# A change to a kernel

A Trainium2 kernel in raw Bass. Each change is traced through the code before it is run; then its result is given, and at the end why.

## The inputs

From the reference program:

~~~python
D_MODEL = 1024
BATCH = 1
SEQ = 256
DEPTH = 1
POOL_GROUPS = 4
POOL_WINDOWS = (2, 4, 8, 16)
POOL_GROUP_W = 128
POOL_W = POOL_GROUPS * POOL_GROUP_W
POOL_OUT_GROUP_W = D_MODEL // POOL_GROUPS
ATTN_HEADS = 16
HEAD_DIM = 64
ATTN_W = ATTN_HEADS * HEAD_DIM
Q_BLOCK = 128
N_BRANCH = 2
IN_W = POOL_W + 3 * ATTN_W + ATTN_HEADS + N_BRANCH * D_MODEL
PEER_HEADS = 8
N_KEYS = 128
N_EXPERTS = N_KEYS * N_KEYS
PEER_HALF = 128
PEER_KEY_DIM = 2 * PEER_HALF
PEER_TOPK = 16
TOK_CHUNK = 128
N_MOD = 6
EPS = 1e-6
NEG_INF = -1e30
DEPTH_2 = 2
N_A_LAYERS = DEPTH_2 // 2
N_B_LAYERS = DEPTH_2 - N_A_LAYERS
D_FF = 2816
RWKV_HEAD = 64
RWKV_HEADS = D_MODEL // RWKV_HEAD
LORA_DECAY = 64
LORA_AAA = 64
LORA_GATE = 160
RWKV_LN_EPS = 64e-5
N_SHIFT_MIX = 6
DIFF_HEAD = 64
DIFF_HEADS = D_MODEL // (2 * DIFF_HEAD)
DIFF_V_HEAD = 2 * DIFF_HEAD
NORM_EPS = 1e-6
SUBLN_EPS = 1e-5
_drawn_inputs = setup_inputs
def setup_inputs(seed=0):
    out = dict(first_inputs(seed))
    for name, value in second_inputs(seed + 1).items():
        if name != "x":
            out[name + "_2"] = value
    return out
def setup_inputs(seed=0):
    import zlib
    import numpy as np
    out = dict(_drawn_inputs(seed))
    spreads = {}
    factors = {'norm1_g': 3.675,
     'pool_scale': 4.824,
     'norm2_g': 8.656,
     'ffn_norm_2': 3.25,
     'mix_norm_2': 4.357,
     'rwkv_w1_2': 7.176,
     'rwkv_w2_2': 6.918,
     'rwkv_a0_2': 4.648,
     'rwkv_k_k_2': 64.0,
     'rwkv_k_a_2': 8.0,
     'rwkv_ln_g_2': 64.0,
     'rwkv_ln_b_2': 64.0,
     'kv_norm_2': 44.414,
     'k_norm_2': 52.389,
     'diff_q_norm_2': 64.0,
     'diff_subln_2': 64.0,
     'diff_lambda_2': 3.587}
    for name, (base, spread) in spreads.items():
        noise = np.random.default_rng([zlib.crc32(name.encode()), seed]).standard_normal(out[name].shape)
        drawn = base * np.exp(spread * noise) if base else spread * noise
        out[name] = __import__('jax').numpy.asarray(drawn.astype(out[name].dtype))
    for name, factor in factors.items():
        out[name] = (out[name] * factor).astype(out[name].dtype)
    return out
~~~

## The kernel

This version passes the check below. Parts that the changes do not touch are left out, as marked.

~~~python
import math
from contextlib import ExitStack
import concourse.bass as bass
from concourse import mybir
F32 = mybir.dt.float32
F32R = mybir.dt.float32r
U32 = mybir.dt.uint32
I32 = mybir.dt.int32
ALU = mybir.AluOpType
ACT = mybir.ActivationFunctionType
AXX = mybir.AxisListType.X
P = 128
D = 1024
T = 256
KT = D // P
TT = T // P
WRING = 3
SLOTW = 2048
CW = SLOTW // KT
# ... lines 20 to 34 left out
BASE, NSLOTS = {}, 0
for _name, _count in PHASES:
    BASE[_name] = NSLOTS
# ... lines 38 to 49 left out
        self.engine, self.done, self.count = engine, done, 0
# ... lines 51 to 56 left out
def build_program(nc, A, out):
    ctx = ExitStack()
    with ctx:
# ... lines 60 to 62 left out
        def S(name):
            if name not in sems:
                sems[name] = ctx.enter_context(nc.semaphore(name))
            return sems[name]
# ... lines 67 to 70 left out
        hf = sb("hf", [P, KT, T])
        hh = sb("hh", [P, KT, T], F32R)
        hl = sb("hl", [P, KT, T], F32R)
# ... lines 74 to 77 left out
        ident = sb("ident", [P, P])
# ... lines 79 to 89 left out
        bank = [ctx.enter_context(nc.psum_tensor(f"bank{i}", [P, 512], F32)) for i in range(8)]
# ... lines 91 to 157 left out
        def load_slot(sp, n, i, src):
            if not (isinstance(n, int) and n < WRING):
                sp.wait_ge(S("w_lo"), n - (WRING - 1))
# ... lines 161 to 185 left out
        def ffn_sp(sp, f):
            base = BASE[f"ffn{f}"]
            w_in = A["ffn_w_in_2"][f // 2, f % 2].rearrange("(k p) c -> p k c", p=P)
            w_out = A["ffn_w_out_2"][f // 2, f % 2].rearrange("(a p) d -> p a d", p=P)
# ... lines 190 to 203 left out
        def split_hi(act, n, i, loaded):
            act.wait_ge(S(f"w_loaded{i}"), loaded)
            if not (isinstance(n, int) and n < WRING):
                act.wait_ge(S("slot_done"), n - (WRING - 1))
            act.activation(w_hi[i][:, :], w_raw[i][:, :], ACT.Copy).then_inc(S("w_hi"), 1)
        def split_lo(dve, n, i):
            dve.wait_ge(S("w_hi"), n + 1)
            dve.tensor_tensor(w_lo[i][:, :], w_raw[i][:, :], w_hi[i][:, :].bitcast(F32), ALU.subtract)\
               .then_inc(S("w_lo"), 1)
        class HiStream:
            def __init__(self, act):
                self.act, self.next = act, 0
            def upto(self, n):
                while self.next <= min(n, NSLOTS - 1):
                    m = self.next
                    split_hi(self.act, m, m % WRING, 16 * (m // WRING + 1))
                    self.next += 1
        class LoStream:
            def __init__(self, dve):
                self.dve, self.next = dve, 0
            def upto(self, n):
# ... lines 225 to 231 stand in the diff
            pe.wait_ge(S("w_lo"), n + 1)
# ... lines 233 to 238 stand in the diff
                            lhs, rhs = wp[:, k, part * P:(part + 1) * P], ap[:, k, :]
                        else:
                            lhs, rhs = ap[:, k, part * P:(part + 1) * P], wp[:, k, :]
                        mm = pe.matmul(b[:, part * CW:(part + 1) * CW], lhs, rhs, start=(k == 0 and m == 0),
                                       stop=(k == KT - 1 and m == 2))
            mm.then_inc(S("slot_done"), 1)
# ... lines 245 to 248 left out
        def norm_parts(n):
            if n in (0, 2):
                parts = [[(tt, slice(0, D))] for tt in range(TT)]
            elif n in (1, 4, 8):
# ... lines 253 to 256 left out
        def norm_squares(act, n):
            seen = [0] * TT
            for ready, pieces in norm_parts(n):
                if n > 0:
                    act.wait_ge(S("x_ready"), ready)
# ... lines 262 to 266 left out
        def norm_act(act, n, hi):
            if n > 0:
                norm_squares(act, n)
            if n in SPLIT:
                for kp in range(4):
                    act.wait_ge(S("norm_hf"), 4 * n + kp + 1)
                    act.activation(hh[:, 2 * kp:2 * kp + 2, :], hf[:, 2 * kp:2 * kp + 2, :], ACT.Copy)\
                       .then_inc(S("norm_hh"), 1)
# ... lines 275 to 287 left out
        def keep_warm(pe, products, b=2):
            for _ in range(products):
                pe.matmul(bank[b][:, 0:T], ident[:, :], ones[:, :], start=True, stop=True)
        def norm_pe(pe, n):
            ready = norm_parts(n)
            if n == 0:
                pe.wait_ge(S("x_loaded"), 16)
            for kp in range(4):
                if n > 0:
                    pe.wait_ge(S("x_ready"), ready[kp][0] if len(ready[0][1]) > 1 else XREADY[n])
                for k in (2 * kp, 2 * kp + 1):
                    for tt in range(TT):
                        mm = pe.transpose(bank[4 + kp][:, (k % 2) * T + tt * P:(k % 2) * T + (tt + 1) * P],
                                          x[:, tt, k * P:(k + 1) * P], ident[:, :])
                mm.then_inc(S("norm_tr"), 1)
            pe.wait_ge(S("norm_rstd"), n + 1)
            for tt in range(TT):
                mm = pe.matmul(bank[3][:, tt * P:(tt + 1) * P], stat[:, 4 + tt:5 + tt].to_broadcast([P, P]), ident[:, :],
# ... lines 306 to 312 stand in the diff
            dve.wait_ge(S("norm_row"), n + 1)
            for kp in range(4):
                dve.wait_ge(S("norm_tr"), 4 * n + kp + 1)
                if scale is None:
                    dve.tensor_tensor(hf[:, 2 * kp:2 * kp + 2, :], bank[4 + kp][:, :].rearrange("p (a t) -> p a t", a=2),
                                      norm_row.unsqueeze(1).to_broadcast([P, 2, T]), ALU.mult)\
                       .then_inc(S("norm_scaled"), 1)
                    continue
                for k in (2 * kp, 2 * kp + 1):
                    src = bank[4 + kp][:, (k % 2) * T:(k % 2 + 1) * T]
                    v = dve.scalar_tensor_tensor(out=hf[:, k, :], in0=src, scalar=scale(k), in1=norm_row,
                                                 op0=ALU.mult, op1=ALU.mult)
                v.then_inc(S("norm_hf"), 1)
            if n > 0:
                norm_rest(dve, n)
        def norm_modulate(dve, n):
            dve.wait_ge(S("mod_dve"), MOD_DVE[f"scale{n}"])
            for kp in range(4):
# ... lines 331 to 334 left out
                v.then_inc(S("norm_hf"), 1)
        def norm_split(dve, n):
            for half in range(2):
                dve.wait_ge(S("norm_hh"), 4 * SPLIT.index(n) + 2 * half + 2)
                k0 = 4 * half
                dve.tensor_tensor(hl[:, k0:k0 + 4, :], hf[:, k0:k0 + 4, :], hh[:, k0:k0 + 4, :].bitcast(F32),
                                  ALU.subtract).then_inc(S("act_split"), 1)
        def norm_rest(dve, n):
            if n < 2:
                norm_modulate(dve, n)
            if n in SPLIT:
                norm_split(dve, n)
        SPLIT = [0, 1, 2, 4, 5, 6, 7, 8]
# ... lines 348 to 369 stand in the diff
                                           ap[:, k, :], start=(k == 0 and m == 0), stop=(k == KT - 1 and m == 2))
                mm.then_inc(S("slot_done"), 1)
            def down(n, i, r, first, last):
                pe.wait_ge(S("w_lo"), n + 1)
                pe.wait_ge(S("ffn_act"), i + (FTILES * f + 1))
                wh = w_hi[r][:, :].rearrange("p (a d) -> p a d", a=2)
                wl = w_lo[r][:, :].rearrange("p (a d) -> p a d", a=2)
                for tt in range(TT):
                    for half in range(2):
                        for a in range(2):
                            rows = slice(a * T + tt * P, a * T + (tt + 1) * P)
                            for m, (ap, wp) in enumerate(((act_hi, wh), (act_lo, wh), (act_hi, wl))):
                                mm = pe.matmul(bank[4 + 2 * tt + half][:, :], ap[:, rows],
                                               wp[:, a, half * 512:(half + 1) * 512],
                                               start=(first and a == 0 and m == 0), stop=(last and a == 1 and m == 2))
                mm.then_inc(S("slot_done"), 1)
            def step(i, first):
                n = i * 3 + (base + 2)
# ... lines 388 to 394 stand in the diff
                step(i, False)
            down(base + 32, FTILES - 1, (base + 32) % WRING, False, True)
        def ffn_act(act, f, hi):
            base = BASE[f"ffn{f}"]
            norm_act(act, {0: 2, 1: 4, 2: 6, 3: 8}[f], hi)
            hi.upto(base + 1)
            def silu(i, n):
# ... lines 402 to 404 left out
                act.activation(silu_g, bank[2][:, :], ACT.Silu).then_inc(S("ffn_silu"), 1)
            def act_round(i, n):
                act.wait_ge(S("ffn_mult"), i + (FTILES * f + 1))
                act.wait_ge(S("slot_done"), n)
                act.activation(act_hi[:, :], act_f, ACT.Copy).then_inc(S("ffn_act_hi"), 1)
# ... lines 410 to 431 left out
        def ffn_dve(dve, f, lo):
# ... lines 433 to 436 left out
            def mult(i, n):
                dve.wait_ge(S("ffn_silu"), i + (FTILES * f + 1))
# ... lines 439 to 468 left out
            for tt in range(TT):
                for half in range(2):
                    part = x[:, tt, half * 512:(half + 1) * 512]
# ... lines 472 to 548 left out
        def setup_pe(pe):
            pe.wait_ge(S("consts"), CONSTS["ident"])
            pe.wait_ge(S("c_loaded"), 16)
            pe.transpose(bank[4][:, 0:KT], c_rows, ident[0:KT, 0:KT]).then_inc(S("setup_tr"), 1)
# ... lines 553 to 605 left out
            return o
        WIN = BASE["w_in"]
# ... lines 608 to 617 stand in the diff
                    mod_turn_pe(pe, (n - 1) // 8)
                if n == WIN + 1:
                    for k in range(KT):
                        mm = pe.matmul(bank[2][0:HEADS, 0:T], w_f[:, k, :], hf[:, k, :], start=(k == 0),
# ... lines 622 to 625 left out
            for g in range(4):
                for half in range(2):
                    mm = pe.matmul(bank[4 + g][:, half * T:(half + 1) * T], w_pool[:, g, half * P:(half + 1) * P],
# ... lines 629 to 632 left out
            for b in range(2):
                pe.wait_ge(S(f"proj_free{b}"), projection_number(U0) // 2)
# ... lines 635 to 656 left out
            def values(h):
                po = DH * (h % 2)
                pe.wait_ge(S("att_pT"), h + 1)
                if h % 2 == 0 and h >= 4:
                    pe.wait_ge(S("att_out"), h // 2 - 1)
# ... lines 662 to 666 left out
            for h in range(HEADS + 4):
                if h < HEADS:
                    scores(h)
                if h < 3:
                    keep_warm(pe, 3, 7)
                if 3 <= h <= HEADS + 2:
# ... lines 673 to 682 stand in the diff
            o = Order(act, S("act_order"))
            act.wait_ge(S("forget_z"), 1)
# ... lines 685 to 690 left out
            act.activation(mask_r, amask[:, :], ACT.Copy).then_inc(S("att_consts"), 1)
            act.wait_ge(S("consts"), CONSTS["ident"])
            act.activation(ident_r, ident[:, :], ACT.Copy).then_inc(S("att_consts"), 1)
            act.wait_ge(S("cumf"), 2)
            act.activation(negf_hi, negf, ACT.Copy).then_inc(S("att_consts"), 1)
        def block1_gate_out(act, n):
            j = n - WIN
            if Q0 <= n < K0:
                b, free = evac_ready(act, n)
                act.activation(qT[:, 2 * j:2 * j + 2, :], b[:, :], ACT.Copy, scale=DH ** -0.5).then_inc(free, 1)
# ... lines 701 to 706 left out
        def block1_act(act, hi):
# ... lines 708 to 712 left out
            for n in range(WIN, WIN + 22):
                hi.upto(n + 2)
                if n == WIN + 3:
                    forget_softplus(act)
                block1_gate_out(act, n)
            def exps(h):
# ... lines 719 to 721 left out
                for qt in range(TT):
                    keys = slice(P * qt, P * qt + P * (qt + 1))
# ... lines 724 to 726 left out
            def copy_out(h):
                act.wait_ge(S("att_turned"), h + 1)
# ... lines 729 to 742 stand in the diff
        def forget_sums(dve, o):
            dve.wait_ge(S("forget_logits"), 1)
# ... lines 745 to 748 left out
            o(dve.tensor_tensor(logf, logf, ftmp, ALU.subtract))
# ... lines 750 to 754 left out
            dve.tensor_tensor(negf_lo, negf, negf_hi.bitcast(F32), ALU.subtract).then_inc(S("att_consts"), 1)
# ... lines 756 to 777 left out
        def block1_dve(dve, lo, o):
# ... lines 779 to 811 left out
            def gate(k):
                dve.wait_ge(S("att_pv"), 2 * k + 2)
                dve.tensor_tensor(hf[:, k, :], bank[6 + k % 2][:, 0:T], gb[:, k, :], ALU.mult).then_inc(S("att_gated"), 1)
                dve.wait_ge(S("att_gated"), k + 1)
                dve.tensor_tensor(hf[:, k, :], hf[:, k, :], ga[:, k, :], ALU.add).then_inc(S("att_out"), 1)
            for h in range(HEADS + 6):
                if h < HEADS:
                    row_max(h)
                if 1 <= h <= HEADS:
# ... lines 821 to 829 stand in the diff
            src = upool
            for b, free in ((projection_number(U0) % 2, projection_number(U0) // 2 + 1),
                            (projection_number(U0 + 1) % 2, projection_number(U0 + 1) // 2 + 1)):
# ... lines 833 to 840 left out
            for g, w in enumerate(POOL_WINDOWS):
                s = win[:, g % 2, g, :]
                dve.scalar_tensor_tensor(out=pooled[:, g, 16:T], in0=s[:, 16:T], scalar=1.0 / w, in1=upool[:, g, 16:T],
                                         op0=ALU.mult, op1=ALU.subtract)
                o(dve.tensor_tensor(s[:, 0:16], s[:, 0:16], inv_count[:, g, :], ALU.mult))
            o.wait()
            for g in range(4):
# ... lines 848 to 853 stand in the diff
                lo.upto(base + j + 2)
                b, free = evac_ready(dve, base + j)
                two = b[:, :].rearrange("p (a t) -> p a t", a=TT)
                part = x[:, :, j * CW:(j + 1) * CW]
                if gate_bc is not None:
                    dve.tensor_tensor(tmp[:, j % 2], two, gate_bc[:, j * CW:(j + 1) * CW].unsqueeze(1)
                                      .to_broadcast([P, TT, CW]), ALU.mult).then_inc(free, 1)
                    dve.wait_ge(free, projection_number(base + j) // 2 + 1)
                    dve.tensor_tensor(part, part, tmp[:, j % 2], ALU.add).then_inc(S("x_ready"), 1)
                else:
                    dve.tensor_tensor(part, part, two, ALU.add).then_inc(free, 1)
                    dve.wait_ge(free, projection_number(base + j) // 2 + 1)
                    dve.sem_inc(S("x_ready"), 1)
        QRY = BASE["query"]
# ... lines 868 to 899 left out
        def unit_columns(u):
            return slice(u * TOPK, (u + 1) * TOPK)
        EARLY_HEADS = 4
        V0_DONE = P + LAG
        def keys_pe(pe):
            pe.wait_ge(S("keys"), 16)
            for g in range(4):
                for j in range(4):
                    mm = pe.transpose(bank[4 + g][:, j * P:(j + 1) * P], keys_rows[:, 4 * g + j, :], ident[:, :])
                mm.then_inc(S("keys_tr"), 1)
# ... lines 910 to 924 stand in the diff
                    pe.wait_ge(S("key_scores_read"), h - 1)
                for tt in range(TT):
                    for i in range(2):
                        c = (tt * 2 + i) * P
                        mm = pe.matmul(bank[2 + h % 2][:, c:c + P], query[:, h % 2, i, tt * P:(tt + 1) * P],
# ... lines 930 to 936 stand in the diff
            for i in range(STEPS):
                unit, at = divmod(i, TOPK)
                if at == 4 and unit < PEER_HEADS - EARLY_HEADS:
                    project(pe, QRY + unit + EARLY_HEADS, hh, hl, "F")
                if at == 9 and unit <= PEER_HEADS - EARLY_HEADS:
                    key_scores(unit + EARLY_HEADS - 1)
                if i >= LAG:
# ... lines 944 to 947 left out
                    for half in range(2):
                        mm = pe.matmul(bank[4 + 2 * tt + half][:, :], diag[:, turn % RROWS, :],
                                       ring_rows[turn % RROWS][:, half * 512:(half + 1) * 512],
                                       start=(r % P == 0), stop=True, skip_group_check=True)
                    mm.then_inc(S(f"row_used{turn % RROWS}"), 1)
        def keys_act(act):
            for g in range(4):
                act.wait_ge(S("keys_tr"), g + 1)
                act.activation(keysT[:, 4 * g:4 * g + 4, :], bank[4 + g][:, :], ACT.Copy).then_inc(S("keysT"), 1)
        def peer_act(act, hi):
            norm_act(act, 1, hi)
            for tt in range(TT):
                for half in range(2):
                    act.wait_ge(S("h2tok_tr"), 2 * tt + half + 1)
                    act.activation(h2tok[:, tt, half * 512:(half + 1) * 512], bank[4 + 2 * tt + half][:, :], ACT.Copy)\
                       .then_inc(S("h2tok"), 1)
            def query_out(h):
# ... lines 965 to 967 left out
                act.activation(query[:, h % 2], b[:, :], ACT.Copy).then_inc(S("query"), 1)
# ... lines 969 to 1044 left out
        def top16(dve, o, values, tops, indices):
            n = range(len(values))
            for b in range(2):
                part = slice(8 * b, 8 * b + 8)
# ... lines 1049 to 1100 left out
        def peer_dve(dve, lo, o):
# ... lines 1102 to 1117 left out
            def add_experts(tt):
                row_consumed(dve, v_turn(tt * P + P - 1))
                for half in range(2):
                    part = slice(half * 512, (half + 1) * 512)
# ... lines 1122 to 1156 left out
        RKV = BASE["rkv"]
        dx, gate_fm = fm(bigs(0)), fm(bigs(0))
        mixed = [fm(bigs(1)), fm(bigs(2))]
        rT, kkT, keyT, vrw, sig, aT = fm(bigs(3)), fm(bigs(1)), fm(bigs(4)), tm(bigs(5)), fm(bigs(6)), fm(bigs(7))
        scratch, kk_squares, growth = fm(bigs(2)), fm(aux[:, 0:SLOTW]), fm(aux[:, 2 * SLOTW:3 * SLOTW])
# ... lines 1162 to 1228 left out
        def head_sums_pe(pe, i, squares):
            pe.wait_ge(S("head_squares"), 4 * (i + 1))
            for k in range(KT):
                half, i = k // 4, k % 4
# ... lines 1233 to 1251 left out
        def head_scale_dve(dve, i, values, gain):
            for kp in range(4):
                dve.wait_ge(S("head_spread"), 4 * i + kp + 1)
                part = values[:, 2 * kp:2 * kp + 2, :]
                dve.scalar_tensor_tensor(out=part, in0=part, scalar=gain, in1=bank[4 + kp][:, :]
                                         .rearrange("p (a t) -> p a t", a=2), op0=ALU.mult, op1=ALU.mult)\
# ... lines 1258 to 1274 stand in the diff
                                   start=(k == 0), stop=(k == KT - 1))
            mm.then_inc(S("lora_mid"), 1)
            for m in range(3):
                pe.wait_ge(S("lora_act"), m + 1)
                for kp in range(4):
# ... lines 1280 to 1282 left out
                    for k in (2 * kp, 2 * kp + 1):
                        o_ = bank[4 + q % 2][:, (k % 2) * T:(k % 2 + 1) * T]
                        cols = slice(k * P, (k + 1) * P)
# ... lines 1286 to 1291 left out
            pe.wait_ge(S("act_split"), SPLITS["mix_k"])
            for n in range(RKV + 4, RKV + 8):
                project(pe, n, hh, hl, "F")
            pe.wait_ge(S("act_split"), SPLITS["mix_v"])
# ... lines 1296 to 1319 left out
            for b in range(2):
                pe.wait_ge(S(f"proj_free{b}"), (projection_number(RKV + 12) + 1 - b) // 2)
# ... lines 1322 to 1326 left out
            keep_warm(pe, 26)
            pe.wait_ge(S("mix_normed"), 1)
            pe.wait_ge(S("bonus_v"), 1)
            for kp in range(4):
                for b, src in ((4 + kp, y_tok), (kp, bigs(5))):
                    for k in (2 * kp, 2 * kp + 1):
                        for tt in range(TT):
# ... lines 1334 to 1344 stand in the diff
            xin, u = vecs[g]
            if st > 0 or pr > 0:
# ... lines 1347 to 1351 left out
            tok = slice(tt * P, (tt + 1) * P)
            for i in range(4):
                h, k = 8 * qq + 2 * i + g, 4 * qq + i
                ch = slice(g * DH, (g + 1) * DH)
# ... lines 1356 to 1425 left out
        def wkv_dve(dve):
# ... lines 1427 to 1430 left out
            for pr, (tt, qq) in enumerate(PAIRS):
                for st in range(STAGES):
                    for g in range(2):
# ... lines 1434 to 1458 left out
                        elif st == 6:
                            dve.tensor_copy(mDt, b[1])
                            v = dve.tensor_tensor(heads(mK), heads(b[3]), each(up_incl), ALU.mult)
                        elif st == 7:
                            dve.tensor_tensor(heads(mD2t), heads(b[3]), each(up_incl), ALU.mult)
                            v = dve.tensor_tensor(u, u, b[1][:, 0:T], ALU.add)
                        elif st in (8, 9):
# ... lines 1466 to 1470 left out
                        v.then_inc(S("wkv_dve"), 1)
# ... lines 1472 to 1481 stand in the diff
                act.activation(rT[:, 2 * j:2 * j + 2, :], b[:, :], ACT.Copy).then_inc(free, 1)
# ... lines 1483 to 1485 left out
            act.activation(mid_a, bank[3][LORA:2 * LORA, 0:T], ACT.Copy).then_inc(S("lora_act"), 1)
            mix_hi(1, 5)
# ... lines 1488 to 1490 left out
            for q in range(12):
# ... lines 1492 to 1498 stand in the diff
                        a = act.activation(gate_fm[:, k, :], src, ACT.Copy)
# ... lines 1500 to 1502 left out
                if q == 3:
                    hi.upto(RKV + 6)
            act.wait_ge(S("act_split"), SPLITS["mix_k"])
            for j in range(4):
                hi.upto(RKV + 4 + j + 2)
                b, free = evac_ready(act, RKV + 4 + j)
                act.activation(keyT[:, 2 * j:2 * j + 2, :], b[:, :], ACT.Copy)
                for k in (2 * j, 2 * j + 1):
                    src = b[:, (k % 2) * T:(k % 2 + 1) * T]
                    act.activation(kkT[:, k, :], src, ACT.Copy, scale=col("k_k", k))
# ... lines 1513 to 1519 left out
            act.wait_ge(S("act_split"), SPLITS["mix_v"])
# ... lines 1521 to 1525 left out
            act.activation(growth, hf[:, :, :], ACT.Exp, scale=DECAY).then_inc(S("decays"), 1)
            act.wait_ge(S("decays"), 1)
            act.activation(carry, carry, ACT.Exp, scale=-DECAY)
            act.activation(hf[:, :, :], hf[:, :, :], ACT.Exp, scale=-DECAY).then_inc(S("decays"), 1)
# ... lines 1530 to 1534 left out
            for j in range(4):
                act.wait_ge(S("bk_turned"), j + 1)
                act.activation(tok_bk[:, j * 512:(j + 1) * 512], bank[4 + j][:, :], ACT.Copy).then_inc(S("bk_tok"), 1)
# ... lines 1538 to 1543 left out
            for kp in range(4):
                act.wait_ge(S("mix_turned"), kp + 1)
                for k in (2 * kp, 2 * kp + 1):
# ... lines 1547 to 1554 stand in the diff
            dve.wait_ge(S("norm_hf"), 16)
            o(dve.tensor_scalar(dx[:, :, 0:1], hf[:, :, 0:1], -1.0, None, ALU.mult))
            o(dve.tensor_tensor(dx[:, :, 1:T], hf[:, :, 0:T - 1], hf[:, :, 1:T], ALU.subtract))
            o.wait()
            def mix(position, m):
# ... lines 1560 to 1572 stand in the diff
            mix(3, 4)
            dve.tensor_scalar(one_minus_ka, vec[:, COL["k_a"]:COL["k_a"] + KT], -1.0, 1.0, ALU.mult, ALU.add)\
               .then_inc(S("one_minus_ka"), 1)
            lo.upto(RKV + 5)
# ... lines 1577 to 1580 left out
            rest(1, 5)
            dve.wait_ge(S("lora_mid"), 3)
# ... lines 1583 to 1589 stand in the diff
                                         ALU.mult, ALU.add))
            lo.upto(RKV + 6)
# ... lines 1592 to 1595 left out
            o(dve.tensor_tensor(tiles, tiles, tile_mid.unsqueeze(2).to_broadcast([P, KT * TT, P]), ALU.subtract))
            o.wait()
            lo.upto(RKV + 7)
            o(dve.tensor_tensor(sig_flat, sums, sig_flat, ALU.subtract))
# ... lines 1600 to 1634 left out
            dve.tensor_tensor(rT, rT, hf[:, :, :], ALU.mult).then_inc(S("wkv_in"), 1)
# ... lines 1636 to 1662 left out
            for kp in range(4):
                dve.wait_ge(S("y_affine"), kp + 1)
                part = scratch[:, 2 * kp:2 * kp + 2, :]
# ... lines 1666 to 1673 stand in the diff
        KV, DQ = BASE["kv"], BASE["diff_q"]
        k_sh, v_sh, q_df = fm(bigs(0)), tm(bigs(1)), fm(bigs(2))
        k_squares, q_squares = fm(bigs(2)), fm(bigs(3))
        def head_out(act, n, values, squares, j):
            b, free = evac_ready(act, n)
            act.activation(values[:, 2 * j:2 * j + 2, :], b[:, :], ACT.Copy)
            act.activation(squares[:, 2 * j:2 * j + 2, :], b[:, :], ACT.Square).then_inc(S("head_squares"), 1)
            act.wait_ge(S("head_squares"), (4 if values is k_sh else 8) + j + 1)
# ... lines 1682 to 1690 stand in the diff
                    head_spread_pe(pe, 1)
            pe.wait_ge(S("head_normed"), 8)
        def kv_act(act, hi):
            norm_act(act, 5, hi)
            for j in range(8):
                hi.upto(KV + j + 2)
                if j < 4:
                    head_out(act, KV + j, k_sh, k_squares, j)
# ... lines 1699 to 1726 left out
        def key_span(qt):
            return slice(P * qt, P * qt + P * (qt + 1))
# ... lines 1729 to 1738 left out
                    .then_inc(S("distances"), 1)
        def diff_pool(pool):
# ... lines 1741 to 1749 stand in the diff
            head_spread_pe(pe, 2)
            pe.wait_ge(S("lam_read"), 1)
            pe.wait_ge(S("head_normed"), 12)
            def scores(h):
                for c in range(2):
                    if h >= 1:
                        pe.wait_ge(S("df_masked"), 2 * h - 1 + c)
                    ch = slice(DH * c, DH * (c + 1))
# ... lines 1758 to 1769 left out
            def values(h):
# ... lines 1771 to 1777 left out
            for h in range(DIFF_HEADS + 3):
# ... lines 1779 to 1782 left out
                if h >= 3:
                    values(h - 3)
            pe.wait_ge(S("mix_normed"), 2)
            for kp in range(4):
                for k in (2 * kp, 2 * kp + 1):
                    for tt in range(TT):
# ... lines 1789 to 1797 stand in the diff
            norm_act(act, 7, hi)
            act.wait_ge(S("lam_sums"), 1)
            act.activation(lam_exp, lam_exp, ACT.Exp).then_inc(S("lam_exp"), 1)
            for j in range(4):
                hi.upto(DQ + j + 2)
                head_out(act, DQ + j, q_df, q_squares, j)
            head_root_act(act, 2)
            hi.upto(DQ + 6)
# ... lines 1806 to 1813 left out
            def copy_out(h):
# ... lines 1815 to 1817 left out
                act.activation(df_pT[:, h % 2, :], bank[4 + h % 2][:, 0:384], ACT.Copy).then_inc(S("df_pT"), 1)
# ... lines 1819 to 1837 left out
            for kp in range(4):
                act.wait_ge(S("mix_scaled"), kp + 5)
                act.activation(hh[:, 2 * kp:2 * kp + 2, :], hf[:, 2 * kp:2 * kp + 2, :], ACT.Copy).then_inc(S("mix_out_hi"), 1)
            hi.upto(BASE["diff_o"] + 5)
        def diff_dve(dve, lo, o):
# ... lines 1843 to 1850 left out
            dve.scalar_tensor_tensor(out=lam_row, in0=lam_exp[:, 1:2], scalar=-LAM_INIT, in1=lam_exp[:, 0:1],
                                     op0=ALU.add, op1=ALU.subtract).then_inc(S("lam_row"), 1)
# ... lines 1853 to 1902 left out
            for kp in range(4):
# ... lines 1904 to 1912 stand in the diff
        def _(sp):
            for name, count in PHASES:
                if name.startswith("ffn"):
                    ffn_sp(sp, int(name[3]))
                elif name == "w_in":
                    front_sp(sp)
                else:
                    for n in range(BASE[name], BASE[name] + count):
                        load_slot(sp, n, n % WRING, slot_source(n))
# ... lines 1922 to 1996 left out
~~~

## The check

Each version is built for the chip and then run in the instruction-level simulator with its race detector on. The run must end, and the outputs must be finite and agree with the reference within bounds. A version can fail by a data race, a semaphore race, a deadlock, NaN or inf, wrong values, a read of memory that it has not written, or a refusal by the build. The simulator fills memory that was never written with NaN and refuses most reads of bytes that still belong to an earlier tile.

## Change 1, to the kernel above

~~~diff
--- before.py
+++ after.py
@@ -225,7 +225,22 @@
                 while self.next <= min(n, NSLOTS - 1):
                     split_lo(self.dve, self.next, self.next % WRING)
                     self.next += 1
-        def project(pe, n, hi, lo, mode):
+        def fresh(pe, hi_name, hi_before, hi_step, split):
+            def hi_ready(k):
+                if k % hi_step == 0:
+                    pe.wait_ge(S(hi_name), hi_before + k // hi_step + 1)
+            def lo_ready(k):
+                if k % 4 == 0:
+                    pe.wait_ge(S("act_split"), SPLITS[split] - 1 + k // 4)
+            return hi_ready, lo_ready
+        def fresh_norm(pe, n):
+            return fresh(pe, "norm_hh", 4 * SPLIT.index(n), 2, f"norm{n}")
+        def fresh_product(pe, out, wide, k, term, w_pair, a_pair):
+            first, last = k == 0 and term == 0, k == KT - 1 and term == 2
+            w, a = ((w_pair[0], a_pair[0]), (w_pair[1], a_pair[0]), (w_pair[0], a_pair[1]))[term]
+            lhs, rhs = (a, w) if wide else (w, a)
+            return pe.matmul(out, lhs, rhs, start=first, stop=last)
+        def project(pe, n, hi, lo, mode, ready=None):
             number = projection_number(n)
             b = bank[number % 2]
             wh, wl = slot_view(w_hi[n % WRING]), slot_view(w_lo[n % WRING])
@@ -233,6 +248,20 @@
             if number >= 2:
                 pe.wait_ge(S(f"proj_free{number % 2}"), number // 2)
             for part in range(2):
+                if part == 0 and ready:
+                    hi_ready, lo_ready = ready
+                    for term in range(3):
+                        for k in range(KT):
+                            if term == 0:
+                                hi_ready(k)
+                            elif term == 2:
+                                lo_ready(k)
+                            if mode == "F":
+                                pair = (wh[:, k, 0:P], wl[:, k, 0:P]), (hi[:, k, :], lo[:, k, :])
+                            else:
+                                pair = (wh[:, k, :], wl[:, k, :]), (hi[:, k, 0:P], lo[:, k, 0:P])
+                            fresh_product(pe, b[:, 0:CW], mode == "T", k, term, *pair)
+                    continue
                 for k in range(KT):
                     for m, (wp, ap) in enumerate(((wh, hi), (wh, lo), (wl, hi))):
                         if mode == "F":
@@ -306,7 +335,7 @@
                                start=True, stop=True)
             mm.then_inc(S("norm_spread"), 1)
             if n > 0:
-                keep_warm(pe, 14)
+                keep_warm(pe, 14 if n == 3 else 4)
         def norm_dve(dve, n, scale):
             dve.wait_ge(S("norm_spread"), n + 1)
             dve.tensor_copy(norm_row, bank[3][:, 0:T]).then_inc(S("norm_row"), 1)
@@ -348,22 +377,32 @@
         XREADY = {1: 4, 2: 6, 3: 10, 4: 14, 5: 18, 6: 18, 7: 22, 8: 26}
         SPLITS = {}
         _total = 0
-        for _step, _n in [("norm0", 2), ("y1", 1), ("norm1", 2), ("norm2", 2), ("mix_r", 1), ("mix_k", 1),
-                          ("mix_v", 1), ("rwkv_y", 1), ("norm4", 2), ("norm5", 2), ("norm6", 2), ("norm7", 2),
-                          ("diff_y", 1), ("norm8", 2)]:
+        for _step, _n in [("norm0", 2), ("y1", 2), ("norm1", 2), ("norm2", 2), ("mix_r", 2), ("mix_k", 1),
+                          ("mix_v", 1), ("rwkv_y", 2), ("norm4", 2), ("norm5", 2), ("norm6", 2), ("norm7", 2),
+                          ("diff_y", 2), ("norm8", 2)]:
             _total += _n
             SPLITS[_step] = _total
         def ffn_pe(pe, f):
             base = BASE[f"ffn{f}"]
             norm = {0: 2, 1: 4, 2: 6, 3: 8}[f]
             norm_pe(pe, norm)
-            pe.wait_ge(S("act_split"), SPLITS[f"norm{norm}"])
-            def up(n, i, r, b, freed):
+            def up(n, i, r, b, freed, ready=None):
                 pe.wait_ge(S("w_lo"), n + 1)
                 if not (isinstance(i, int) and i + f == 0):
                     pe.wait_ge(S(freed), i + FTILES * f)
                 wh, wl = slot_view(w_hi[r]), slot_view(w_lo[r])
                 for part in range(2):
+                    if part == 0 and ready:
+                        hi_ready, lo_ready = ready
+                        for term in range(3):
+                            for k in range(KT):
+                                if term == 0:
+                                    hi_ready(k)
+                                elif term == 2:
+                                    lo_ready(k)
+                                fresh_product(pe, b[:, 0:T], False, k, term, (wh[:, k, 0:P], wl[:, k, 0:P]),
+                                              (hh[:, k, :], hl[:, k, :]))
+                        continue
                     for k in range(KT):
                         for m, (wp, ap) in enumerate(((wh, hh), (wh, hl), (wl, hh))):
                             mm = pe.matmul(b[:, part * T:(part + 1) * T], wp[:, k, part * P:(part + 1) * P],
@@ -388,7 +427,7 @@
                 up(n, i + 1, (base + 2) % WRING, bank[2], "ffn_silu")
                 up(n + 1, i + 1, (base + 3) % WRING, bank[3], "ffn_mult")
                 down(n + 2, i, (base + 4) % WRING, first, False)
-            up(base, 0, base % WRING, bank[2], "ffn_silu")
+            up(base, 0, base % WRING, bank[2], "ffn_silu", fresh_norm(pe, norm))
             up(base + 1, 0, (base + 1) % WRING, bank[3], "ffn_mult")
             step(0, True)
             with pe.Fori(1, FTILES - 1) as i:
@@ -608,10 +647,9 @@
         Q0, K0, V0, U0, GA0, GB0 = WIN, WIN + 4, WIN + 8, WIN + 12, WIN + 14, WIN + 18
         def block1_pe(pe):
             pe.wait_ge(S("mod_dve"), MOD_DVE["sh1_sc1"])
-            keep_warm(pe, 10)
-            pe.wait_ge(S("act_split"), SPLITS["norm0"])
+            keep_warm(pe, 3)
             for n in range(WIN, WIN + 22):
-                project(pe, n, hh, hl, "T" if V0 <= n < U0 else "F")
+                project(pe, n, hh, hl, "T" if V0 <= n < U0 else "F", fresh_norm(pe, 0) if n == WIN else None)
                 if MOD_FRONT + n < MOD_SLOTS:
                     mod_pe(pe, MOD_FRONT + n)
                 if n in (9, 17):
@@ -673,10 +711,9 @@
                     turn(h - 3)
                 if h >= 4:
                     values(h - 4)
-            keep_warm(pe, 13)
-            pe.wait_ge(S("act_split"), SPLITS["y1"])
+            keep_warm(pe, 2)
             for n in range(BASE["w_out"], BASE["w_out"] + 4):
-                project(pe, n, hh, hl, "T")
+                project(pe, n, hh, hl, "T", fresh(pe, "y1_hi", 0, 2, "y1") if n == BASE["w_out"] else None)
                 if n == BASE["w_out"] + 1:
                     keys_pe(pe)
         def forget_softplus(act):
@@ -729,14 +766,19 @@
                 if h >= 2:
                     act.wait_ge(S("att_pv"), h - 1)
                 act.activation(att_pT[:, h % 2, :], bank[4 + h % 2][:, 0:384], ACT.Copy).then_inc(S("att_pT"), 1)
+            def y1_hi(kp):
+                act.wait_ge(S("att_out"), 2 * kp + 2)
+                act.activation(hh[:, 2 * kp:2 * kp + 2, :], hf[:, 2 * kp:2 * kp + 2, :], ACT.Copy).then_inc(S("y1_hi"), 1)
             for h in range(HEADS + 3):
                 if h < HEADS:
                     exps(h)
                 if h >= 3:
                     copy_out(h - 3)
+                if h in (12, 16, 18):
+                    y1_hi((h - 12) // 3)
             act.wait_ge(S("att_out"), HEADS // 2)
             act.dma_start(keys_rows, A["peer_sub_keys"][0].rearrange("h i n c -> n (h i) c")).then_inc(S("keys"), 16)
-            act.activation(hh[:, :, :], hf[:, :, :], ACT.Copy).then_inc(S("y1_hi"), 1)
+            y1_hi(3)
             hi.upto(BASE["w_out"] + 4)
             keys_act(act)
             hi.upto(BASE["w_out"] + 5)
@@ -821,9 +863,7 @@
                     normalise(h - 1)
                 if h >= 7 and h % 2 == 1:
                     gate((h - 7) // 2)
-            dve.wait_ge(S("y1_hi"), 1)
-            dve.tensor_tensor(hl[:, :, :], hf[:, :, :], hh[:, :, :].bitcast(F32), ALU.subtract)\
-               .then_inc(S("act_split"), 1)
+            split_rest(dve, hf, "y1_hi", 0)
             residual(dve, lo, BASE["w_out"], gt1)
         def pool_windows(dve, o):
             win = big[:, 7 * SLOTW:8 * SLOTW].rearrange("p (b g t) -> p b g t", b=2, g=4)
@@ -848,6 +888,12 @@
                 dve.tensor_tensor(pooled[:, g, 0:16], win[:, g % 2, g, 0:16], upool[:, g, 0:16], ALU.subtract)\
                    .then_inc(S("pooled"), 1)
         res_count = [0]
+        def split_rest(dve, values, hi_name, hi_before):
+            for half in range(2):
+                k = slice(4 * half, 4 * half + 4)
+                dve.wait_ge(S(hi_name), hi_before + 2 * half + 2)
+                dve.tensor_tensor(hl[:, k, :], values[:, k, :], hh[:, k, :].bitcast(F32), ALU.subtract)\
+                   .then_inc(S("act_split"), 1)
         def residual(dve, lo, base, gate_bc=None):
             tmp = big[:, 0:2 * 512].rearrange("p (b a c) -> p b a c", b=2, a=TT)
             for j in range(4):
@@ -910,15 +956,15 @@
         def peer_pe(pe):
             pe.wait_ge(S("keysT"), 4)
             norm_pe(pe, 1)
-            pe.wait_ge(S("norm_hf"), 8)
-            for tt in range(TT):
-                for half in range(2):
-                    for j in range(4):
-                        k = 4 * half + j
-                        mm = pe.transpose(bank[4 + 2 * tt + half][:, j * P:(j + 1) * P],
-                                          hf[:, k, tt * P:(tt + 1) * P], ident[:, :])
-                    mm.then_inc(S("h2tok_tr"), 1)
-            pe.wait_ge(S("act_split"), SPLITS["norm1"])
+            def turn_h2():
+                pe.wait_ge(S("norm_hf"), 8)
+                for tt in range(TT):
+                    for half in range(2):
+                        for j in range(4):
+                            k = 4 * half + j
+                            mm = pe.transpose(bank[4 + 2 * tt + half][:, j * P:(j + 1) * P],
+                                              hf[:, k, tt * P:(tt + 1) * P], ident[:, :])
+                        mm.then_inc(S("h2tok_tr"), 1)
             def key_scores(h):
                 pe.wait_ge(S("query"), h + 1)
                 if h >= 2:
@@ -930,7 +976,9 @@
                                        keysT[:, 2 * h + i, :], start=True, stop=True)
                 mm.then_inc(S("key_scores"), 1)
             for h in range(EARLY_HEADS):
-                project(pe, QRY + h, hh, hl, "F")
+                project(pe, QRY + h, hh, hl, "F", fresh_norm(pe, 1) if h == 0 else None)
+                if h == 0:
+                    turn_h2()
                 if h >= 1:
                     key_scores(h - 1)
             pe.wait_ge(S("h2tok"), 4)
@@ -1258,17 +1306,16 @@
                    .then_inc(S("head_normed"), 1)
         def rwkv_pe(pe):
             norm_pe(pe, 3)
-            keep_warm(pe, 16)
-            pe.wait_ge(S("act_split"), SPLITS["mix_r"])
+            keep_warm(pe, 6)
             for n in range(RKV, RKV + 4):
-                project(pe, n, hh, hl, "F")
+                project(pe, n, hh, hl, "F", fresh(pe, "mix_hi", 0, 2, "mix_r") if n == RKV else None)
             pe.wait_ge(S("lora_w"), 16 * 7)
             for m, (w, o_) in enumerate(((lw1, bank[2][0:LORA, 0:T]), (la1, bank[3][LORA:2 * LORA, 0:T]))):
-                pe.wait_ge(S("mixed"), 2 + m)
+                pe.wait_ge(S("mixed"), 1 + m)
                 for k in range(KT):
                     mm = pe.matmul(o_, w[:, k, :], mixed[(1 + m) % 2][:, k, :], start=(k == 0), stop=(k == KT - 1))
                 mm.then_inc(S("lora_mid"), 1)
-            pe.wait_ge(S("mixed"), 4)
+            pe.wait_ge(S("mixed"), 3)
             for b, c0, c1 in ((6, 0, P), (7, P, LORA_G)):
                 for k in range(KT):
                     mm = pe.matmul(bank[b][0:c1 - c0, 0:T], lg1[:, k, c0:c1], mixed[1][:, k, :],
@@ -1334,11 +1381,9 @@
                             mm = pe.transpose(bank[b][:, (k % 2) * T + tt * P:(k % 2) * T + (tt + 1) * P],
                                               src[:, tt * D + k * P:tt * D + (k + 1) * P], ident[:, :])
                 mm.then_inc(S("mix_turned"), 1)
-            pe.wait_ge(S("mix_scaled"), 4)
-            keep_warm(pe, 8)
-            pe.wait_ge(S("act_split"), SPLITS["rwkv_y"])
+            keep_warm(pe, 7)
             for n in range(BASE["rwkv_o"], BASE["rwkv_o"] + 4):
-                project(pe, n, hh, hl, "T")
+                project(pe, n, hh, hl, "T", fresh(pe, "mix_out_hi", 0, 2, "rwkv_y") if n == BASE["rwkv_o"] else None)
         def wkv_stage(pe, pr, tt, qq, st, g):
             b = bank[4 * g:4 * g + 4]
             mD, mDt, mD2, mD2t, mT, mE, mK = mats[g]
@@ -1472,10 +1517,13 @@
         def rwkv_act(act, hi):
             norm_act(act, 3, hi)
             def mix_hi(i, position):
-                act.wait_ge(S("mixed"), position)
+                act.wait_ge(S("mixed"), position - 1)
                 act.wait_ge(S("slot_done"), RKV + 4 * i)
                 act.activation(hh[:, :, :], mixed[(position - 1) % 2], ACT.Copy).then_inc(S("mix_hi"), 1)
-            mix_hi(0, 1)
+            for kp in range(4):
+                act.wait_ge(S("mixed_r"), kp + 1)
+                act.activation(hh[:, 2 * kp:2 * kp + 2, :], mixed[0][:, 2 * kp:2 * kp + 2, :], ACT.Copy)\
+                   .then_inc(S("mix_hi"), 1)
             for j in range(4):
                 hi.upto(RKV + j + 2)
                 b, free = evac_ready(act, RKV + j)
@@ -1492,7 +1540,7 @@
                 m, kp = q // 4, q % 4
                 act.wait_ge(S("lora_out"), q + 1)
                 if q == 8:
-                    act.wait_ge(S("mixed"), 6)
+                    act.wait_ge(S("mixed"), 5)
                 for k in (2 * kp, 2 * kp + 1):
                     src = bank[4 + q % 2][:, (k % 2) * T:(k % 2 + 1) * T]
                     if m == 2:
@@ -1547,8 +1595,10 @@
                     a = act.activation(scratch[:, k, :], bank[4 + kp][:, (k % 2) * T:(k % 2 + 1) * T], ACT.Identity,
                                        scale=col("ln_g", k), bias=col("ln_b", k))
                 a.then_inc(S("y_affine"), 1)
-            act.wait_ge(S("mix_scaled"), 4)
-            act.activation(hh[:, :, :], scratch, ACT.Copy).then_inc(S("mix_out_hi"), 1)
+            for kp in range(4):
+                act.wait_ge(S("mix_scaled"), kp + 1)
+                act.activation(hh[:, 2 * kp:2 * kp + 2, :], scratch[:, 2 * kp:2 * kp + 2, :], ACT.Copy)\
+                   .then_inc(S("mix_out_hi"), 1)
             hi.upto(BASE["rwkv_o"] + 5)
         def rwkv_dve(dve, lo, o):
             norm_dve(dve, 3, lambda k: col("mix0", k))
@@ -1560,13 +1610,16 @@
                 for k in range(KT):
                     v = dve.scalar_tensor_tensor(out=mixed[(position - 1) % 2][:, k, :], in0=dx[:, k, :],
                                                  scalar=col(f"mu{m}", k), in1=hf[:, k, :], op0=ALU.mult, op1=ALU.add)
-                v.then_inc(S("mixed"), 1)
+                    if position == 1 and k % 2:
+                        v.then_inc(S("mixed_r"), 1)
+                if position > 1:
+                    v.then_inc(S("mixed"), 1)
             def rest(i, position):
-                dve.wait_ge(S("mix_hi"), i + 1)
+                dve.wait_ge(S("mix_hi"), i + 4)
                 dve.tensor_tensor(hl[:, :, :], mixed[(position - 1) % 2], hh[:, :, :].bitcast(F32), ALU.subtract)\
                    .then_inc(S("act_split"), 1)
             mix(1, 0)
-            rest(0, 1)
+            split_rest(dve, mixed[0], "mix_hi", 0)
             mix(2, 3)
             lo.upto(RKV + 2)
             dve.wait_ge(S("act_split"), SPLITS["mix_r"])
@@ -1583,7 +1636,7 @@
             mix(6, 2)
             sums = hf[:, :, :].rearrange(flat)
             sig_flat = bigs(6)
-            dve.wait_ge(S("mixed"), 6)
+            dve.wait_ge(S("mixed"), 5)
             dve.wait_ge(S("lora_out_read"), 4)
             for j in range(KT * TT):
                 o(dve.tensor_tensor_scan(sums[:, j * P:(j + 1) * P], ones[:, 0:P], sig_flat[:, j * P:(j + 1) * P], 0.0,
@@ -1666,8 +1719,7 @@
                 o(dve.tensor_tensor(part, part, bank[kp][:, :].rearrange("p (a t) -> p a t", a=2), ALU.add))
                 o.wait()
                 dve.tensor_tensor(part, part, gate_fm[:, 2 * kp:2 * kp + 2, :], ALU.mult).then_inc(S("mix_scaled"), 1)
-            dve.wait_ge(S("mix_out_hi"), 1)
-            dve.tensor_tensor(hl[:, :, :], scratch, hh[:, :, :].bitcast(F32), ALU.subtract).then_inc(S("act_split"), 1)
+            split_rest(dve, scratch, "mix_out_hi", 0)
             residual(dve, lo, BASE["rwkv_o"])
         def rwkv_pool(pool):
             norm_pool(pool, 3)
@@ -1682,9 +1734,8 @@
             act.sem_inc(free, 1)
         def kv_pe(pe):
             norm_pe(pe, 5)
-            pe.wait_ge(S("act_split"), SPLITS["norm5"])
             for j in range(8):
-                project(pe, KV + j, hh, hl, "F" if j < 4 else "T")
+                project(pe, KV + j, hh, hl, "F" if j < 4 else "T", fresh_norm(pe, 5) if j == 0 else None)
                 if j == 4:
                     head_sums_pe(pe, 1, k_squares)
                 if j == 5:
@@ -1741,9 +1792,8 @@
             norm_pool(pool, 7)
         def diff_pe(pe):
             norm_pe(pe, 7)
-            pe.wait_ge(S("act_split"), SPLITS["norm7"])
             for n in range(DQ, DQ + 4):
-                project(pe, n, hh, hl, "F")
+                project(pe, n, hh, hl, "F", fresh_norm(pe, 7) if n == DQ else None)
             pe.wait_ge(S("lam_row"), 1)
             pe.matmul(bank[2][:, 0:1], ones[0:1, 0:P], lam_row, start=True, stop=True).then_inc(S("lam_column"), 1)
             head_sums_pe(pe, 2, q_squares)
@@ -1789,9 +1839,8 @@
                         mm = pe.transpose(bank[4 + kp][:, (k % 2) * T + tt * P:(k % 2) * T + (tt + 1) * P],
                                           o_tok[:, tt, k * P:(k + 1) * P], ident[:, :])
                 mm.then_inc(S("mix_turned"), 1)
-            pe.wait_ge(S("act_split"), SPLITS["diff_y"])
             for n in range(BASE["diff_o"], BASE["diff_o"] + 4):
-                project(pe, n, hh, hl, "T")
+                project(pe, n, hh, hl, "T", fresh(pe, "mix_out_hi", 4, 2, "diff_y") if n == BASE["diff_o"] else None)
         def diff_act(act, hi):
             act.wait_ge(S("x_ready"), XREADY[4])
             act.dma_start(lam_rows, A["diff_lambda_2"].rearrange("o (a b) c -> o a b c", a=2)).then_inc(S("lam_loaded"), 16)
@@ -1904,9 +1953,7 @@
                 dve.wait_ge(S("mix_turned"), kp + 5)
                 dve.tensor_scalar(hf[:, 2 * kp:2 * kp + 2, :], bank[4 + kp][:, :].rearrange("p (a t) -> p a t", a=2),
                                   subln_gain, None, ALU.mult).then_inc(S("mix_scaled"), 1)
-            dve.wait_ge(S("mix_out_hi"), 5)
-            dve.tensor_tensor(hl[:, :, :], hf[:, :, :], hh[:, :, :].bitcast(F32), ALU.subtract)\
-               .then_inc(S("act_split"), 1)
+            split_rest(dve, hf, "mix_out_hi", 4)
             residual(dve, lo, BASE["diff_o"])
         block = ctx.enter_context(nc.Block())
         @block.sync
~~~

### Trace

1. Hunks in order.
   - New `fresh`, `fresh_norm`, `fresh_product`; `project` gains `ready` (banks 0/1; `norm_hh`, `act_split`).
   - `norm_pe`: fewer `keep_warm` products (bank 2).
   - `SPLITS`: y1, mix_r, rwkv_y and diff_y count 2. FFN `up` gains `ready` (bank 2).
   - `block1_pe`: two whole waits removed, shorter warmups.
   - `block1_act`: `y1_hi` in four pieces. `block1_dve`: `split_rest`.
   - `peer_pe`: `turn_h2` moves behind the first query projection (banks 4 to 7).
   - `rwkv_pe`/`rwkv_act`/`rwkv_dve`: `mixed_r` is new, `mixed` is renumbered, `mix_hi` gives 4+1+1, `mix_out_hi` gives 4. Before `rwkv_o`, the `mix_scaled` and `act_split` waits go, and the warmup stays, now `keep_warm(pe, 7)`.
   - kv and diff: whole waits replaced by fresh ones; the diff split uses offset 4.

2. Do the three terms of `fresh_product` still form the product? Term 0 is wh·hi, term 1 is wl·hi, term 2 is wh·lo. The old triple was (wh,hi), (wh,lo), (wl,hi), so it is the same set. Start is at k=0, term 0; stop is at k=7, term 2. Part 0 writes `b[:, 0:CW]`, 256 columns. Part 1 then starts in the same bank. The Trainium skill's PSUM page says `first_mm` clears bits over the bank and not data. Part 0 is finished by then, so its sums stand. For "T", `lhs = a` is `hi[:, k, 0:P]` and `rhs` is `wh[:, k, :]`, which agrees with the old branch at part 0.

3. Are the counts in `fresh` right? `hi_ready` waits at k=0,2,4,6 for before+1 to before+4. For norm0 that is `norm_hh` 1..4, and `norm_act` increments once per pair. For norm4, `SPLIT.index(4)` is 3, so 13..16, after three earlier norms of four. `lo_ready` waits at k=0 for `SPLITS - 1` and at k=4 for `SPLITS`. Norm0: 1 and 2. Y1 is now 4: 3 and 4. Each matches one half of `split_rest` or `norm_split`. Mix_k and mix_v remain one increment each through `rest`. These agree.

4. Can the earlier `y1_hi` calls in the exps loop deadlock? At h=12 kp is 0, waiting `att_out` 2; at h=16 kp is 1, waiting 4; at h=18 kp is 2, waiting 6. `gate(1)` is at vector trip 9, `gate(3)` at 13, `gate(5)` at 17. `gate(5)` needs `att_pv` 12, hence `values(11)`, which needs `att_pT` 12 from `copy_out(11)` at scalar trip 14. That precedes trip 18. `gate(3)` needs `values(7)`, whose `copy_out(7)` is at scalar trip 10, before 16. `gate(1)` needs `copy_out(3)`, at trip 6. No cycle appears. The copied `hf` pair is final, because `att_out` is incremented by the add. The last piece is `y1_hi(3)`, waiting 8. Whether a left-out attention line uses `hh` is not visible.

5. Does `turn_h2` overwrite anything? It waits `norm_hf` 8, given after all four norm1 pairs have left banks 4 to 7. The first query projection writes bank 0 or 1 only. The scalar engine waits `h2tok_tr` before `query_out`, and PE reaches `turn_h2` without needing a query read. `project(QRY + 1)` comes after it. This does not stall.

6. Is `mixed` renumbered everywhere visible? Position 1 now signals `mixed_r` at k=1,3,5,7. Positions 2..6 give `mixed` 1..5. The lora waits become 1, 2, then 3 for position 4. `mix_hi(1, 5)` waits 4, q==8 waits 5, and the scan waits 5. `rest(1, 5)` waits `mix_hi` 5 = 4+1, and the last rest waits 6. All visible uses agree.

7. For diff, `mix_out_hi` before the phase is now 4. PE waits 5..8, and `split_rest(dve, hf, "mix_out_hi", 4)` waits 6 and 8. These are consistent. The transposes there go to banks 4 to 7, and no warmup follows them.

8. Now the end of `rwkv_pe`. Before `rwkv_o`, the turn loop is `for b, src in ((4 + kp, y_tok), (kp, bigs(5)))`. For kp=0 it fills banks 4 and 0; for kp=1, 5 and 1; for kp=2, 6 and 2; for kp=3, 7 and 3. Each trip ends with `mm.then_inc(S("mix_turned"), 1)`. Bank 2 therefore holds turned `bigs(5)` for k=4 and 5, both halves of 256 columns.

9. Who reads bank 2, and when? In `rwkv_dve`: `dve.wait_ge(S("y_affine"), kp + 1)`, then `o(dve.tensor_tensor(part, part, bank[kp][:, :]..., ALU.add))`. At kp=2 this reads all 512 columns of bank 2. The signal after the read is `mix_scaled`, reaching 3 at kp=2. `y_affine` 3 itself comes from the scalar engine after `mix_turned` 3.

10. Who writes bank 2 next? The old code had `pe.wait_ge(S("mix_scaled"), 4)` and then `keep_warm(pe, 8)`, so the read was over. The new code goes from the last `mix_turned` straight to `keep_warm(pe, 7)`. With default `b=2` each product is `pe.matmul(bank[b][:, 0:T], ident, ones, start=True, stop=True)`, writing columns 0..255 of bank 2. Could PE queue order help? It puts the write after the transposes, which makes the loss certain if the read is later. It says nothing of the vector engine.

11. Is there another wait between them? The hunk prints these lines adjacent: the increment, then `keep_warm(pe, 7)`, then `project`. The fresh waits for `mix_out_hi` sit inside `project`, after the warmup. So nothing orders PE's write of bank 2 with the vector read at kp=2. That read has to pass two scalar affines per pair and the work of kp=0 and 1, while PE needs only the kp=3 transposes. The likely course is that `ones`-by-identity data replaces the k=4 part before it is read. The PSUM page also calls a PE write beside a vector read of one bank and quadrant a collision. The race stands on every schedule, as no semaphore joins the two.

12. A second spot here: `project(BASE["rwkv_o"])` starts at `mix_out_hi` 1, which implies only `mix_scaled` 1, so bank 0 has been read. If its projection number is odd it writes bank 1 without waiting for the kp=1 read. `projection_number` is left out, so this stays open. The other shortened warmups, in `norm_pe`, before `w_out` and `w_in` and after norm 3, already ran in bank 2 with no wait directly before them, so only their length changes.

13. Weighing: the counts, terms, splits and loops hold. The removed `mix_scaled` wait leaves bank 2 unguarded, and this fault is unconditional. Wrong values may follow, but the race detector should report the unordered write and read first. The forecast is a data race on bank 2 before the `rwkv_o` projection.

Verdict before the run: it fails with a data race (chance of passing: 4 in 100).

### Result

The version failed with a data race.

~~~text
PsumBankConflict: PSUM bank conflict (core 0): DVE READ(bank2) and the earlier PE WRITE(bank2) both use PSUM bank 2, partitions 0-31, and nothing orders them: the earlier instruction is PE instruction #5614 and engine DVE is only synchronized with PE instructions through #5599.
Prior Instruction I-13479 :  PE Matmult out=[dt.float32@bank2_set:[[512, 128], [1, 256]]] in=[dt.float32@ones_set:[[256, 128], [1, 256]], dt.float32@ident_set:[[128, 128], [1, 128]]] start_tensor_calc=True stop_tensor_calc=True tile_size=(128, 128) tile_position=(0, 0) 
Current Instruction I-7241 : DVE TensorTensor wait:S[y_affine]>=3 out=[dt.float32@big_set+5120:[[16384, 128], [1, 512]]] in=[dt.float32@big_set+5120:[[16384, 128], [1, 512]], dt.float32@bank2_set:[[512, 128], [1, 512]]] op=AluOpType.add  update:S[dve_order]++1
~~~

## Trying a fix

Steps 8 to 11 found it: PE #5614 is a product of `keep_warm(pe, 7)`; DVE's `y_affine` >= 3 add reads bank 2, synchronized with PE only through #5599. Waiting for `mix_scaled` 3 supplies the order, and covers the kp=1 read of step 12 too.

~~~diff
--- before.py
+++ after.py
@@ -1382,4 +1382,5 @@
                                               src[:, tt * D + k * P:tt * D + (k + 1) * P], ident[:, :])
                 mm.then_inc(S("mix_turned"), 1)
+            pe.wait_ge(S("mix_scaled"), 3)
             keep_warm(pe, 7)
             for n in range(BASE["rwkv_o"], BASE["rwkv_o"] + 4):
~~~

`mix_scaled` 3 follows the vector reads of banks 0, 1 and 2, so the warmup and all four `rwkv_o` projections write banks already read. All `mix_turned` increments precede the wait in PE order, and the increments it counts need nothing later from PE, so no deadlock arises. Increment 4 follows the counted ones on the same engine. The remaining risk is a second fault in the early starts elsewhere, where left-out lines decide. Chance of passing: 88 in 100.

The patched version passed the check.

The pass confirms that the added wait orders the bank 2 read before the warmup, and exposes no further fault; the patched version was not run on a chip. It cures the fault. Since the wait stands before `project` too, it gives up part of the early start: the first `rwkv_o` product can no longer begin at `mix_out_hi` 1, before the kp=1 and kp=2 reads.

## Why change 1 failed

The deciding rule is the one in the message: two engines' uses of one PSUM bank and partition range need an order. Before the change, `pe.wait_ge(S("mix_scaled"), 4)` gave it, by holding the warmup until all four vector reads were over.

A chip would be harmed too (not run). `start=True` overwrites 256 columns with ones, so a later read takes wrong data. A simultaneous access is `PSUM_COLLISION` by the Trainium skill's page "PSUM — Partial Sum Buffer".

The trace in hindsight. Steps 8 to 11 decided it, and they hold.

Step 12 is false where it says the other warmups ran "with no wait directly before them". In `block1_pe`, `pe.wait_ge(S("mod_dve"), MOD_DVE["sh1_sc1"])` stands directly before `keep_warm(pe, 10)`, now 3, and remains.

Step 12's bank 1 doubt rests on the left-out `projection_number`. In the patched version the wait for `mix_scaled` 3 orders the kp=1 read before the projections whatever the parity, so the pass leaves that question open. Step 6's "the last rest waits 6" and step 4's doubt about `hh` also rest on left-out lines; the pass shows only that the simulator found no fault there.

To carry over. When a consumer wait is removed so that matmuls can start early, check filler matmuls left in its place: find the bank their default argument writes and whether another engine's use of that bank was ordered only by the removed wait.
